# A change to a kernel

A Trainium2 kernel in raw Bass. Each change is traced through the code before it is run; then its result is given, and at the end why.

## The inputs

From the reference program:

~~~python
D_MODEL = 1024
BATCH = 1
SEQ = 256
DEPTH = 2
N_MIXERS = 2
N_CONV_LAYERS = (DEPTH + 1) // 2
N_MLA_LAYERS = DEPTH // 2
N_DENSE_LAYERS = (DEPTH + 1) // 2
N_MOE_LAYERS = DEPTH // 2
CONV_WIDTH = 3
N_HEADS = 8
QK_NOPE_DIM = 128
QK_ROPE_DIM = 64
QK_HEAD_DIM = QK_NOPE_DIM + QK_ROPE_DIM
V_HEAD_DIM = 128
Q_LORA_RANK = 384
KV_LORA_RANK = 256
ROPE_THETA = 10000.0
Q_BLOCK = 128
D_FF_DENSE = 2816
N_EXPERTS = 8
TOP_K = 2
D_FF_EXPERT = 2048
EPS = 1e-6
N_A_LAYERS = (DEPTH + N_MIXERS - 1) // N_MIXERS
N_B_LAYERS = DEPTH // N_MIXERS
ATTN_HEAD_DIM = 128
ATTN_HEADS = D_MODEL // ATTN_HEAD_DIM
MOBA_BLOCK = 256
MOBA_TOPK = 3
Q_CHUNK = 128
SSM_EXPAND = 2
SSM_D_INNER = SSM_EXPAND * D_MODEL
SSM_HEAD_DIM = 64
SSM_HEADS = SSM_D_INNER // SSM_HEAD_DIM
SSM_GROUPS = 8
SSM_HEADS_PER_GROUP = SSM_HEADS // SSM_GROUPS
SSM_STATE = 128
SSM_CONV = 4
SSM_CHUNK = 128
SSM_CONV_DIM = SSM_D_INNER + 2 * SSM_GROUPS * SSM_STATE
D_FF = 2816
_drawn_inputs = setup_inputs
def setup_inputs(seed=0):
    out = dict(first_inputs(seed))
    for name, value in second_inputs(seed + 1).items():
        if name != "x":
            out[name + "_2"] = value
    return out
def setup_inputs(seed=0):
    import zlib
    import numpy as np
    out = dict(_drawn_inputs(seed))
    spreads = {}
    factors = {'mla_q_a_norm': 8.0,
     'mla_kv_a_norm': 5.093,
     'mla_q_norm': 8.0,
     'mla_k_norm': 6.369,
     'attn_q_norm_2': 5.921,
     'attn_k_norm_2': 6.226,
     'ssm_conv_b_2': 3.164,
     'ffn2_norm_2': 5.463,
     'ssm_d_2': 2.784,
     'ssm_norm_2': 10.627}
    for name, (base, spread) in spreads.items():
        noise = np.random.default_rng([zlib.crc32(name.encode()), seed]).standard_normal(out[name].shape)
        drawn = base * np.exp(spread * noise) if base else spread * noise
        out[name] = __import__('jax').numpy.asarray(drawn.astype(out[name].dtype))
    for name, factor in factors.items():
        out[name] = (out[name] * factor).astype(out[name].dtype)
    return out
~~~

## The kernel

This version passes the check below. Parts that the changes do not touch are left out, as marked.

~~~python
import itertools
import numpy as np
import concourse.bass as bass
from concourse import mybir
from concourse.alu_op_type import AluOpType as ALU
from contextlib import ExitStack
F32 = mybir.dt.float32
F32R = mybir.dt.float32r
I32 = mybir.dt.int32
ACT = mybir.ActivationFunctionType
AX = mybir.AxisListType
P = 128
SEQ = 256
NT = SEQ // P
D = 1024
KT = D // P
RAW = 6
SPLIT = 3
# ... lines 19 to 24 left out
HEADS = 8
# ... lines 26 to 43 left out
def program(nc, a, out):
    ctx = ExitStack()
    with ctx:
        def sb(name, shape, dt=F32):
            return ctx.enter_context(nc.sbuf_tensor(name, shape, dt))
        def sem(name):
            return ctx.enter_context(nc.semaphore(name))
# ... lines 51 to 60 left out
        actB_hi = sb("actB_hi", [P, KT, SEQ], F32R)
        actB_lo = sb("actB_lo", [P, KT, SEQ], F32R)
# ... lines 63 to 96 left out
        gu = ctx.enter_context(nc.psum_tensor("gu", [P, 2, 512], F32))
        tp = ctx.enter_context(nc.psum_tensor("tp", [P, 2, 512], F32))
# ... lines 99 to 160 left out
        A, B = (actA_hi, actA_lo), (actB_hi, actB_lo)
# ... lines 162 to 165 left out
        def latent_mixer():
            norm_stage((V_MIX, 8))
            stage("mla", slabs=14, tp=3, hi=3, x=2)
# ... lines 169 to 175 left out
        def state_space_mixer():
            norm_stage((V_MIX2, 8))
            stage("ssm", slabs=33, tp=20, hi=12, x=2)
# ... lines 179 to 184 left out
        ml_k = [area(1920 + 1024 * n, 1024).rearrange("p (t h n) -> p t h n", t=NT, h=4) for n in range(2)]
        ml_v = area(3968, 2048).rearrange("p (t n) -> p t n", t=NT)
        ml_q = [area(6016 + 768 * n, 768).rearrange("p (t h n) -> p t h n", t=NT, h=2) for n in range(2)]
        ml_query_rope = [area(1408 + 256 * n, 256).rearrange("p (t h n) -> p t h n", t=NT, h=2) for n in range(2)]
        ml_key_rope = [area(7552 + 512 * n, 512).rearrange("p (t h n) -> p t h n", t=NT, h=4) for n in range(2)]
        ml_square, lat_square, key_square = area(8576, 1024), [area(8576, 512), area(2944, 768)], area(9088, 128)
# ... lines 191 to 199 left out
        causal_ready, rope_zero = sem("causal_ready"), sem("rope_zero")
        ml_key = area(11904, 128).rearrange("p (t n) -> p t n", t=NT)
# ... lines 202 to 208 stand in the diff
             "tables", "down", "keys", "evac", "squared", "summed", "rstd", "ready", "transposed", "staged", "turned",
             "rstaged", "scores", "bias", "exp", "prob", "probT", "probcopy", "values", "ohi", "olo", "half", "gain")]
# ... lines 211 to 221 left out
        mb_S, mb_T, mb_P = [gu[:, 1], tp[:, 0]], gu[:, 0], tp[:, 1]
        (mb_tables, mb_evac, mb_squared, mb_summed, mb_rstd, mb_ready, mb_transposed, mb_staged, mb_scores, mb_bias, mb_exp,
         mb_prob, mb_probT, mb_probcopy, mb_values, mb_ohi, mb_olo, mb_half) = [sem("mb_" + n) for n in (
             "tables", "evac", "squared", "summed", "rstd", "ready", "transposed", "staged", "scores", "bias", "exp",
# ... lines 226 to 246 left out
        for before, f, after in zip([None] + stages[:-1], stages, stages[1:] + [None]):
# ... lines 248 to 252 left out
        for f, after in zip(stages, stages[3:]):
            f.after_next = after.kind
        for f, after, next_after in zip(stages, stages[1:], stages[2:]):
# ... lines 256 to 273 left out
        def small(n, at=0):
            return silu_g[:, :, :].rearrange("p t n -> p (t n)")[:, at:at + n]
        def small2(n, at=0):
# ... lines 277 to 338 left out
        cum_T, cum_rows = gu[0:2 * SSM_HEADS, 0, 0:SEQ], hT_hi[:, 0:SEQ]
# ... lines 340 to 351 left out
        def mb_before(table, at):
            return sum(g < at for g in table)
# ... lines 354 to 360 stand in the diff
        ML_P = tuple(g + 8 for g in ML_T)
        def ml_bank(c, t):
            return (acc[:, 2 + t], gu[:, t], acc[:, t], acc[:, 2 + t], acc[:, t], acc[:, 2 + t], acc[:, t], acc[:, 2 + t])[c]
        banks_pair = [acc[:, 0:2, :], acc[:, 2:4, :], gu[:, :, :]]
        def banks_pair_of(n):
# ... lines 366 to 410 left out
        def in_pair(kt, odd, base=2):
# ... lines 412 to 445 left out
        def _(pool):
# ... lines 447 to 487 left out
            for f in stages_used:
# ... lines 489 to 560 left out
                elif f.kind == "mla":
# ... lines 562 to 567 left out
                    pool.tensor_scalar(lat_ss[:, 0, :], lat_ss[:, 0, :], 1.0 / Q_RANK, EPS, ALU.mult, ALU.add)
                    pool.drain()
                    pool.tensor_tensor(lat_rstd[:, 0, :], lat_ss[:, 0, :], n_half[:, 0:NT], ALU.pow).then_inc(lat_root, 1)
# ... lines 571 to 576 stand in the diff
                            pool.drain()
                        pool.tensor_tensor(qk_rstd[:, w, at], qk_ss[:, w, at], n_half[:, 0:8 if w else 4], ALU.pow
                                           ).then_inc(ml_rstd, 1)
        @block.scalar
        def _(act):
            def split_hi(base, k, i, per):
# ... lines 583 to 586 left out
                act.activation(whi[:, n0 % SPLIT, 0:w], raw[:, n0 % RAW, 0:w], ACT.Copy).then_inc(slab_hi, 1)
            def ahead(base, k, i=0, per=0):
                if base + k + 2 < total_slabs:
                    split_hi(base, k + 2, i, per)
# ... lines 591 to 597 left out
            def norm_hi(f, bs):
                v, g0 = f.gain
                for b in bs:
                    act.wait_ge(tp_full, f.u0 + b + 1)
                    for j in range(2):
                        r = act.activation(actA_hi[:, 2 * b + j, :], norm_bank(f, b)[:, j * SEQ:(j + 1) * SEQ],
                                           ACT.Copy, scale=col(v, g0 + 2 * b + j))
# ... lines 605 to 625 left out
            def ffn(f, opening=False, rest=False):
                C = f.C
                def t_hi(c, i, ex, to=hT):
                    act.wait_ge(tp_full, f.u0 + c + 1 + 2 * i + C * ex)
                    act.activation(to[0], tp[:, (f.u0 + c) % 2], ACT.Copy).then_inc(tp_hi, 1)
# ... lines 631 to 655 left out
            def first_silu(f):
                act.wait_ge(gu_half, f.c0 + 1)
                act.activation(silu_g[:, 0, :], gu[:, 0, 0:FC], ACT.Silu, scale=n_rstd[:, f.m - 1, 0:1]).then_inc(gu_silu, 1)
                used(act, f.s0, 1)
                act.activation(silu_g[:, 1, :], gu[:, 1, 0:FC], ACT.Silu, scale=n_rstd[:, f.m - 1, 1:2]).then_inc(gu_silu, 1)
            def routed(f):
# ... lines 662 to 670 left out
                def odd_operand():
                    act.drain()
                    act.activation(xg_hi[1], xg_odd, ACT.Copy).then_inc(odd_hi_done, 1)
                def result(e, odd):
                    act.wait_ge(y_stored, 16 * e)
                    act.activation(y_out[odd], acc[:, 0:2, :].rearrange("p b n -> p (b n)"), ACT.Copy).then_inc(yg_hi_done, 1)
# ... lines 677 to 679 left out
                def last_result(n):
# ... lines 681 to 684 left out
                    act.activation(yg_hi[:, 512 * n:512 * n + 512], acc[:, n], ACT.Copy).then_inc(yg_hi_done, 1)
                def at(k, ex, first, last, pair):
# ... lines 687 to 694 left out
                    if kind == "up_b":
                        used(act, f.s0, k, 0, C // 2 * ex)
                        act.activation(silu_g[:, 0, :], gu[:, c % 2, 0:FC], ACT.Silu).then_inc(gu_silu, 2)
                    t = 0 if first and k == 2 else c + 1 if kind == "down" and k != 3 * C - 1 else None
                    if t is not None:
# ... lines 700 to 704 left out
                        act.activation(to[0][:, 0:2 * P], bank[:, 0:2 * P], ACT.Copy).then_inc(tp_hi, 1)
# ... lines 706 to 718 left out
            def mla(f):
                def positions_of(n):
                    return range(ML_AT[n], ML_AT[n] + (6 if n in (5, 6, 8, 9) else 8))
                def down_copied(c):
                    used(act, f.s0, 2 * c + 1)
                    bank, cs = ((gu, slice(Q_RANK, DOWN)), (acc, slice(0, Q_RANK)))[c]
                    for t in range(NT):
                        r = act.activation(mla_dn[:, t, cs], bank[:, t, 0:cs.stop - cs.start], ACT.Copy,
                                           scale=n_rstd[:, f.m - 1, t:t + 1])
                    r.then_inc(ml_down, 1)
                def latent_hi(b):
                    act.wait_ge(tp_full, f.u0 + b + 1)
                    for j in range(2 if b < 2 else 1):
                        kt = 6 + j if b == 0 else 2 * (b - 1) + j
                        v = col(V_KVA, j) if b == 0 else col(V_QA, kt)
                        r = act.activation((actB_hi if b == 0 else actA_hi)[:, kt, :],
                                           tp[:, (f.u0 + b) % 2, j * SEQ:(j + 1) * SEQ], ACT.Copy, scale=v)
# ... lines 736 to 745 left out
                def keys_copied(quad):
                    act.wait_ge(ml_keys, quad + 1)
                    act.wait_ge(lat_root, 1)
                    for t in range(NT):
                        r = act.activation(ml_k[quad][:, t].rearrange("p h n -> p (h n)"), ml_bank(4 * quad, t), ACT.Copy,
# ... lines 751 to 757 stand in the diff
                    used(act, f.s0, 4 + 3 * quad)
                    for t in range(NT):
                        r = act.activation(ml_v[:, t, 512 * quad:512 * (quad + 1)], ml_bank(4 * quad + 1, t), ACT.Copy,
                                           scale=lat_rstd[:, 1, t:t + 1])
                    r.then_inc(ml_evac, 1)
                def queries_copied(pair):
                    quad, odd = pair // 2, pair % 2
                    used(act, f.s0, 5 + 3 * quad + odd)
                    act.wait_ge(lat_root, 2)
                    v = ml_q[odd].rearrange("p t h n -> p t (h n)")
                    for t in range(NT):
# ... lines 769 to 775 stand in the diff
                    act.wait_ge(ml_turned, pair + 1)
                    if pair >= 2:
                        act.wait_ge(ml_scores, 2 * (pair - 1))
                    act.activation(ml_kT[pair % 2], ml_Pb[:, SEQ:], ACT.Copy)
                    for odd in range(2):
                        d = slice(QK_ROPE * odd, QK_ROPE * odd + QK_ROPE)
                        r = act.activation(ml_qT[odd][pair % 2][d], ml_Pb[d, 0:SEQ].rearrange("p (t n) -> p t n", t=NT), ACT.Copy)
                    r.then_inc(ml_rstaged, 1)
                def staged(h):
                    act.wait_ge(ml_transposed, h + 1)
                    if h >= 2:
                        act.wait_ge(ml_scores, h - 1)
                    act.activation(ml_qkT[h % 2][:, 0:SEQ], ml_T[:, 0:SEQ], ACT.Copy, scale=ml_gains[:, 2:3])
                    act.activation(ml_qkT[h % 2][:, SEQ:], ml_T[:, SEQ:], ACT.Copy).then_inc(ml_staged, 1)
                def exponents(h):
# ... lines 791 to 793 left out
                    for t in range(NT):
                        cs = slice(t * P, (2 * t + 1) * P)
                        r = act.activation(ml_p[h % 2][:, cs], ml_S[h % 2][:, cs], ACT.Exp, bias=s_neg[:, h, t:t + 1],
                                           scale=ml_stat(qk_rstd, 0, h, t), accum_out=s_sum[:, h, t:t + 1])
                    r.then_inc(ml_exp, 1)
                def probs_copied(h):
                    act.wait_ge(ml_probT, h + 1)
                    if h >= 3:
                        act.wait_ge(ml_values, h - 2)
# ... lines 803 to 809 stand in the diff
                    for g in positions_of(n):
                        if g == 16:
# ... lines 812 to 818 left out
                            latent_squares(1)
                        if g == 34:
# ... lines 821 to 826 stand in the diff
                            values_copied(0)
                        if g == 46:
# ... lines 829 to 835 left out
                        if g == 66:
                            queries_copied(2)
# ... lines 838 to 854 stand in the diff
                        norm_squares(f.before)
                norm_early(f.after)
            def moba(f):
                def evacuated(c):
# ... lines 859 to 861 left out
                    for t in range(NT):
                        r = act.activation(qkv[:, t, cs], mb_bank(c, t), ACT.Copy, scale=n_rstd[:, f.m - 1, t:t + 1])
# ... lines 864 to 870 left out
                def staged(h):
                    act.wait_ge(mb_transposed, h + 1)
                    if h >= 2:
                        act.wait_ge(mb_scores, h - 1)
                    act.activation(mb_qkT[h % 2], mb_T, ACT.Copy).then_inc(mb_staged, 1)
# ... lines 876 to 884 left out
                def probs_copied(h):
                    act.wait_ge(mb_probT, h + 1)
                    if h >= 5:
                        act.wait_ge(mb_values, h - 4)
                    act.activation(mb_pT[h % 5], mb_P[:, 0:384], ACT.Copy).then_inc(mb_probcopy, 1)
                def values_hi(h):
                    act.wait_ge(mb_values, h + 1)
                    act.activation(actB_hi[:, h, :], mb_T[:, 0:SEQ], ACT.Copy).then_inc(mb_ohi, 1)
# ... lines 893 to 914 left out
            def ssm(f):
# ... lines 916 to 936 left out
                def step_copied(n):
# ... lines 938 to 943 left out
                    act.activation(cb_buf[n % 2], gu[:, 0, 0:P], ACT.Copy).then_inc(sd_cbe, 1)
# ... lines 945 to 954 left out
                def step_state(n):
                    act.wait_ge(sd_y, n + 1)
                    act.activation(state, gu[:, 0, 256:512], ACT.Copy).then_inc(sd_st, 1)
# ... lines 958 to 984 left out
                act.activation(dt_heads, dt_psum, ACT.Copy).then_inc(dt_copied, 1)
                for p in range(16):
# ... lines 987 to 999 left out
                    if p == 8:
                        act.wait_ge(cum_full, 1)
                        act.activation(cum_rows[0:2 * SSM_HEADS], cum_T, ACT.Copy).then_inc(cum_hi, 1)
# ... lines 1003 to 1026 left out
            def tables():
# ... lines 1028 to 1031 left out
                act.activation(router_hi[:, :], router_w[:, :], ACT.Copy).then_inc(router_split, 1)
# ... lines 1033 to 1043 left out
            for f in stages_used[1:]:
# ... lines 1045 to 1049 left out
                elif f.kind == "router":
# ... lines 1051 to 1054 left out
                    act.activation(logits_T, acc[0:EXPERTS, 0, 0:SEQ], ACT.Copy).then_inc(router_copied, 1)
                    act.wait_ge(norm_rstd, f.m)
                    act.activation(rows_hi[:, 0, :], x[:, 0, :], ACT.Copy, scale=n_rstd[:, f.m - 1, 0:1]).then_inc(rows_hi_done, 1)
                    act.wait_ge(router_shift, 1)
                    act.activation(rt[1], rt[0], ACT.Exp).then_inc(router_exp, 1)
                    act.activation(rows_hi[:, 1, :], x[:, 1, :], ACT.Copy, scale=n_rstd[:, f.m - 1, 1:2]).then_inc(rows_hi_done, 1)
# ... lines 1061 to 1068 left out
                elif f.kind == "conv_in":
                    for n in range(12):
                        ahead(f.s0, n)
                        g = n // 3
                        if n % 3 == 0:
                            used(act, f.s0, n)
                            act.activation(cT, banks6[n % 3], ACT.Copy).then_inc(conv_c, 1)
                        if n % 3 == 2:
                            act.wait_ge(conv_g, g + 1)
                            act.activation(actB_hi[:, 2 * g:2 * g + 2, :].rearrange("p b n -> p (b n)"), gT,
                                           ACT.Copy).then_inc(conv_hi, 1)
# ... lines 1080 to 1089 left out
        def _(dve):
            dve.memset(zero_r[:, :].bitcast(F32), 0.0).then_inc(zero_ready, 1)
            def split_lo(base, k, i, per):
# ... lines 1093 to 1095 left out
                dve.tensor_tensor(wlo[:, n0 % SPLIT, 0:w], raw[:, n0 % RAW, 0:w], whi[:, n0 % SPLIT, 0:w].bitcast(F32),
                                  ALU.subtract).then_inc(slab_split, 1)
            def ahead(base, k, i=0, per=0):
                if base + k + 2 < total_slabs:
                    split_lo(base, k + 2, i, per)
# ... lines 1101 to 1147 left out
            def ffn(f, opening=False, rest=False):
                C = f.C
                def t_lo(c, i, ex, to=hT):
                    dve.wait_ge(tp_hi, f.h0 + c + 1 + 2 * i + C * ex)
                    dve.tensor_tensor(to[1], tp[:, (f.u0 + c) % 2], to[0].bitcast(F32),
                                      ALU.subtract).then_inc(tp_read, 1)
# ... lines 1154 to 1187 left out
            def mla(f):
                half = QK_ROPE // 2
                def latent_lo(b):
                    dve.wait_ge(tp_hi, f.h0 + b + 1)
                    hi, lo = B if b == 0 else A
# ... lines 1193 to 1212 left out
                def keys_summed(quad):
                    dve.wait_ge(ml_squared, 3 * quad + 1)
# ... lines 1215 to 1218 left out
                    dve.scalar_tensor_tensor(ss, ss, 1.0 / (QK_NOPE + QK_ROPE),
                                             rope_key_mean[:, :].unsqueeze(2).broadcast_to([P, NT, 4]), ALU.mult, ALU.add
                                             ).then_inc(ml_summed, 1)
# ... lines 1222 to 1227 left out
                def queries_summed(pair):
                    quad, odd = pair // 2, pair % 2
                    dve.wait_ge(ml_squared, 3 * quad + 2 + odd)
                    dve.tensor_reduce(qk_ss[:, 0, 4 * pair:4 * pair + 4],
                                      ml_square[:, 0:768].rearrange("p (g n) -> p g n", n=QK_NOPE + QK_ROPE), AX.X,
                                      ALU.add).then_inc(ml_summed, 1)
                def queries_rotated(pair):
                    quad, odd = pair // 2, pair % 2
                    dve.wait_ge(ml_evac, (3, 4, 7, 8)[pair])
                    rotated(0, ml_q[odd][:, :, :, QK_NOPE:], ml_query_rope[odd], 2).then_inc(ml_ready, 1)
                def maxima(h):
                    dve.wait_ge(ml_scores, h + 1)
                    if h == 0:
                        dve.wait_ge(causal_ready, 1)
                    for t in range(NT):
                        v = ml_S[h % 2][:, t * P:(2 * t + 1) * P]
                        dve.tensor_tensor_reduce(v, v, causal[:, (1 - t) * P:], 1.0, -3e38, ALU.add, ALU.max,
                                                 s_max[:, h, t:t + 1])
                    dve.drain()
                    if h % 2 == 0:
                        dve.wait_ge(ml_rstd, (2, 3, 5, 6)[h // 2])
                    for t in range(NT):
                        r = dve.scalar_tensor_tensor(s_neg[:, h, t:t + 1], s_max[:, h, t:t + 1], -1.0,
                                                     ml_stat(qk_rstd, 0, h, t), ALU.mult, ALU.mult)
                    r.then_inc(ml_bias, 1)
                def normalised(h):
                    dve.wait_ge(ml_exp, h + 1)
                    dve.reciprocal(s_inv[:, h, :], s_sum[:, h, :])
                    dve.drain()
                    for t in range(NT):
                        v = ml_p[h % 2][:, t * P:(2 * t + 1) * P]
                        r = dve.tensor_scalar(v, v, s_inv[:, h, t:t + 1], None, ALU.mult)
# ... lines 1260 to 1267 stand in the diff
                        if g == 21:
                            latent_lo(0)
                        if g == 26:
                            dve.wait_ge(ml_tables, 2)
                            rope_key()
# ... lines 1273 to 1278 stand in the diff
                            keys_scaled(0)
                        if g == 46:
                            queries_rotated(0)
                            queries_summed(0)
                        if g == 52:
                            queries_rotated(1)
# ... lines 1285 to 1307 stand in the diff
                used(dve, f.s0, 13)
                add_half(1, lambda t: acc[:, 2 + t])
            def moba(f):
# ... lines 1311 to 1327 left out
                def rotated(w, quad):
                    v, (by_cos, by_sin) = terms(w, quad)
                    dve.drain()
                    dve.tensor_tensor(v[:, :, :, 0:half], by_cos[:, :, :, 0:half], by_sin[:, :, :, 0:half], ALU.subtract)
# ... lines 1332 to 1340 left out
                def maxima(h):
                    dve.wait_ge(mb_scores, h + 1)
                    if h == 0:
                        dve.wait_ge(causal_ready, 1)
                    for t in range(NT):
                        v = mb_S[h % 2][:, t * P:(2 * t + 1) * P]
                        dve.tensor_tensor_reduce(v, v, causal[:, (1 - t) * P:], 1.0, -3e38, ALU.add, ALU.max,
                                                 s_max[:, h, t:t + 1])
                    dve.drain()
                    if h % 4 == 0:
                        dve.wait_ge(mb_rstd, 2 * (h // 4) + 1)
                    for t in range(NT):
                        r = dve.scalar_tensor_tensor(s_neg[:, h, t:t + 1], s_max[:, h, t:t + 1], -1.0,
                                                     mb_stat(qk_rstd, 0, h, t), ALU.mult, ALU.mult)
                    r.then_inc(mb_bias, 1)
                def normalised(h):
                    dve.wait_ge(mb_exp, h + 1)
                    dve.reciprocal(s_inv[:, h, :], s_sum[:, h, :])
                    dve.drain()
                    for t in range(NT):
                        v = mb_p[:, t * P:(2 * t + 1) * P]
                        r = dve.tensor_scalar(v, v, s_inv[:, h, t:t + 1], None, ALU.mult)
                    r.then_inc(mb_prob, 1)
                def values_lo(h):
                    dve.wait_ge(mb_ohi, h + 1)
                    dve.tensor_tensor(actB_lo[:, h, :], mb_T[:, 0:SEQ], actB_hi[:, h, :].bitcast(F32),
                                      ALU.subtract).then_inc(mb_olo, 1)
# ... lines 1368 to 1443 left out
            def routed(f):
# ... lines 1445 to 1453 left out
                def odd_operand(q):
                    dve.wait_ge(odd_hi_done, q + 1)
                    dve.tensor_tensor(xg_lo[1], xg_odd, xg_hi[1].bitcast(F32), ALU.subtract).then_inc(odd_lo_done, 1)
                def last_result_lo(n):
                    cs = slice(512 * n, 512 * n + 512)
                    dve.wait_ge(yg_hi_done, EXPERTS + n)
                    dve.tensor_tensor(yg_lo[:, cs], acc[:, n], yg_hi[:, cs].bitcast(F32), ALU.subtract).then_inc(yg_lo_done, 1)
# ... lines 1461 to 1465 left out
                def at(k, ex, first, last, pair):
# ... lines 1467 to 1475 left out
                    if kind == "up_b":
                        dve.wait_ge(gu_silu, 2 * (f.c0 + c + 1) + 2 * C * ex)
                        dve.tensor_tensor(h_tok[:, 0, :], gu[:, c % 2, FC:2 * FC], silu_g[:, 0, :], ALU.mult).then_inc(gu_read, 2)
# ... lines 1479 to 1481 left out
                    if t is not None:
                        dve.wait_ge(tp_hi, f.h0 + t + 1 + C * ex)
                        hi, lo = hT_spare if last and t == C - 1 else hT
                        dve.tensor_tensor(lo[:, 0:2 * P], tp[:, (f.u0 + t) % 2, 0:2 * P], hi[:, 0:2 * P].bitcast(F32),
                                          ALU.subtract).then_inc(tp_read, 1)
# ... lines 1487 to 1510 left out
            def router(f):
# ... lines 1512 to 1515 left out
                def rows_low(t):
                    dve.wait_ge(rows_hi_done, t + 1)
                    dve.scalar_tensor_tensor(rows_lo[:, t, :], x[:, t, :], n_rstd[:, f.m - 1, t:t + 1],
                                             rows_hi[:, t, :].bitcast(F32), ALU.mult, ALU.subtract).then_inc(rows_lo_done, 1)
# ... lines 1520 to 1530 left out
                dve.tensor_tensor(shifted, logits, row(mx), ALU.subtract).then_inc(router_shift, 1)
# ... lines 1532 to 1620 left out
            def ssm(f):
# ... lines 1622 to 1701 left out
                for p in range(16):
# ... lines 1703 to 1725 left out
                    elif p == 9:
# ... lines 1727 to 1730 left out
                        dve.tensor_tensor(decay0, gu[:, 1, 64:96], neg_cum[:, 0:32], ALU.add).then_inc(cum_neg, 2)
# ... lines 1732 to 1794 left out
            for f in stages_used[1:]:
# ... lines 1796 to 1808 left out
                elif f.kind == "conv_in":
                    for n in range(12):
# ... lines 1811 to 1827 left out
                        if n % 3 == 2:
# ... lines 1829 to 1834 left out
                            dve.tensor_tensor(actB_lo[:, 2 * g:2 * g + 2, :].rearrange("p b n -> p (b n)"), gT,
                                              actB_hi[:, 2 * g:2 * g + 2, :].rearrange("p b n -> p (b n)").bitcast(F32),
                                              ALU.subtract).then_inc(conv_lo, 1)
# ... lines 1838 to 1851 left out
        def _(pe):
# ... lines 1853 to 1939 left out
            def ffn(f, opening=False, rest=False):
# ... lines 1941 to 1949 left out
                def at(k, i, ex):
# ... lines 1951 to 1979 left out
                    def up(t, kt):
                        ts = slice(t * P, (t + 1) * P)
                        return three(gu[:, t], actA_hi[:, k0 + kt, ts], actA_lo[:, k0 + kt, ts], w[0][:, kt], w[1][:, kt],
# ... lines 1983 to 2005 left out
                    if k == 1:
                        if f.gates is None:
                            pe.wait_ge(x_ready, f.x0)
                        for b in range(4 if f.gates is None else 0):
                            pe.matmul(acc[:, b].rearrange("p (a n) -> p a n", a=4), zero_r[:, :],
# ... lines 2011 to 2021 stand in the diff
                    if mb_before(ML_P, at):
                        pe.wait_ge(ml_probcopy, mb_before(ML_P, at))
                def turned(pair):
                    quad = pair // 2
                    pe.wait_ge(ml_ready, (2, 3, 5, 6)[pair])
                    probs_free(ML_R[pair])
                    for w in range(2):
                        v = ml_key_rope[quad][:, :, 2 * (pair % 2):2 * (pair % 2) + 2] if w else ml_query_rope[pair % 2]
                        for t in range(NT):
                            r = pe.transpose(ml_Pb[:, w * SEQ + t * P:w * SEQ + (t + 1) * P], v[:, t].rearrange("p h n -> p (h n)"),
                                             ident[:, :])
                    r.then_inc(ml_turned, 1)
                def transposed(h):
# ... lines 2035 to 2041 stand in the diff
                            r = pe.transpose(ml_T[:, w * SEQ + t * P:w * SEQ + (t + 1) * P], v, ident[:, :])
                    r.then_inc(ml_transposed, 1)
                def scores(h):
                    pe.wait_ge(ml_rstaged, h // 2 + 1)
                    pe.wait_ge(ml_staged, h + 1)
# ... lines 2047 to 2051 left out
                    for t in range(NT):
                        o = ml_S[h % 2][:, t * P:(2 * t + 1) * P]
# ... lines 2054 to 2056 left out
                def probs(h):
                    pe.wait_ge(ml_prob, h + 1)
                    probs_free(ML_P[h])
                    for b in range(3):
                        r = pe.transpose(ml_Pb[:, b * P:(b + 1) * P], ml_p[h % 2][:, b * P:(b + 1) * P], ident[:, :])
# ... lines 2062 to 2074 stand in the diff
                            turned(pair)
                    for h in range(HEADS):
                        if g == ML_T[h]:
                            transposed(h)
                        if g == ML_T[h] + 2:
                            scores(h)
                        if g == ML_P[h]:
                            probs(h)
                        if g == ML_V[h]:
                            values(h)
                def latents_T(b):
# ... lines 2086 to 2088 left out
                    for j in range(2 if b < 2 else 1):
                        c0 = (3 + j if b == 0 else 2 * (b - 1) + j) * P
                        for t in range(NT):
                            r = pe.transpose(tp[:, u % 2, (2 * j + t) * P:(2 * j + t + 1) * P], mla_dn[:, t, c0:c0 + P], ident[:, :])
                    r.then_inc(tp_full, 1)
                def down(n):
# ... lines 2095 to 2098 left out
                    for j in range(4):
# ... lines 2100 to 2104 left out
                        for t in range(NT):
                            ts = slice(t * P, (t + 1) * P)
                            r = three((gu, acc)[n // 2][:, t, 0:width], actA_hi[:, kt, ts], actA_lo[:, kt, ts], w[0][:, j], w[1][:, j],
# ... lines 2108 to 2112 left out
                def keys_values(n):
                    quad, sl = n // 7, (f.s0 + n) % SPLIT
                    w = [z[:, sl].rearrange("p (k n) -> p k n", k=2) for z in (whi, wlo)]
                    for part in range(2):
                        if quad:
                            pe.wait_ge(ml_evac, 3 + part)
                        else:
                            pe.wait_ge((tp_read, ml_down)[part], (f.u0 + 1, 1)[part])
                        for j in range(2):
                            for t in range(NT):
                                ts, cs = slice(t * P, (t + 1) * P), slice(512 * part, 512 * (part + 1))
                                r = three(ml_bank(4 * quad + part, t), actB_hi[:, 6 + j, ts], actB_lo[:, 6 + j, ts],
# ... lines 2125 to 2132 left out
                def queries(n):
                    pair, sl = n - 5 if n < 7 else n - 6, (f.s0 + n) % SPLIT
                    w = [z[:, sl, 0:1152].rearrange("p (k n) -> p k n", n=384) for z in (whi, wlo)]
                    pe.wait_ge(ml_evac, (0, 1, 5, 6)[pair]) if pair else pe.wait_ge(tp_read, f.u0 + 3)
                    for kt in range(3):
                        for t in range(NT):
                            ts = slice(t * P, (t + 1) * P)
                            r = three(ml_bank(4 * (pair // 2) + 2 + pair % 2, t)[:, 0:384], actA_hi[:, kt, ts], actA_lo[:, kt, ts],
# ... lines 2141 to 2144 left out
                def out_part(n, half):
                    sl = (f.s0 + n) % SPLIT
                    w = [z[:, sl].rearrange("p (k n) -> p k n", k=2) for z in (whi, wlo)]
# ... lines 2148 to 2153 stand in the diff
                                      kt == 0, kt == 7)
                            if j and t:
# ... lines 2156 to 2162 left out
                for n in range(14):
# ... lines 2164 to 2166 left out
                    elif n in (4, 7):
                        keys_values(n)
# ... lines 2169 to 2175 stand in the diff
                            out_part(n, half)
            def moba(f):
                def bank_free(at):
                    pe.wait_ge(mb_staged, mb_before(MB_T, at))
                    if mb_before(MB_V, at):
                        pe.wait_ge(mb_olo, mb_before(MB_V, at))
                def transposed(h):
                    if h % 4 == 0:
                        pe.wait_ge(mb_ready, 2 * (h // 4) + 2)
                    if h:
                        bank_free(MB_T[h])
# ... lines 2187 to 2207 left out
                def values(h):
                    pe.wait_ge(mb_probcopy, h + 1)
                    bank_free(MB_V[h])
                    pT = mb_pT[h % 5]
# ... lines 2212 to 2215 left out
                    pe.matmul(mb_T[:, P:SEQ], v[1], pT[:, SEQ:], start=False, stop=True).then_inc(mb_values, 1)
# ... lines 2217 to 2636 left out
    for a, at, name in ((0, 0, "norm_mix"), (0, 16, "norm_ffn"), (0, 32, "conv_w"), (0, 56, "mla_q_a_norm"),
                        (0, 59, "mla_kv_a_norm"), (0, 61, "ffn1_norm_2"), (0, 77, "mix_norm_2"), (0, 93, "ffn2_norm_2"),
                        (1, 0, "ssm_conv_w_2"), (2, 0, "ssm_conv_b_2"), (2, 32, "ssm_norm_2")):
# ... lines 2640 to 2676 left out
    for quad in range(2):
# ... lines 2678 to 2683 left out
    for w, quad in ((0, 0), (1, 0), (0, 1), (1, 1), (2, 0), (2, 1)):
# ... lines 2685 to 2722 left out
~~~

## The check

Each version is built for the chip and then run in the instruction-level simulator with its race detector on. The run must end, and the outputs must be finite and agree with the reference within bounds. A version can fail by a data race, a semaphore race, a deadlock, NaN or inf, wrong values, a read of memory that it has not written, or a refusal by the build. The simulator fills memory that was never written with NaN and refuses most reads of bytes that still belong to an earlier tile.

## Change 1, to the kernel above

~~~diff
--- before.py
+++ after.py
@@ -202,7 +202,8 @@
         ml_cos, ml_sin = [[area(12032 + 128 * (2 * w + n), 128).rearrange("p (t n) -> p t n", t=NT) for w in range(2)]
                           for n in range(2)]
         ml_qkT = [v[:, :, :].rearrange("p t n -> p (t n)") for v in (h_tok, silu_g)]
-        ml_S, ml_T, ml_Pb = [gu[:, 1], tp[:, 0]], gu[:, 0], tp[:, 1]
+        ml_S, ml_T, ml_Pb = [gu[:, 1], gu[:, 0]], tp[:, 0], tp[:, 1]
+        ml_O = gu[:, :, 3 * P:4 * P]
         (ml_tables, ml_down, ml_keys, ml_evac, ml_squared, ml_summed, ml_rstd, ml_ready, ml_transposed, ml_staged, ml_turned,
          ml_rstaged, ml_scores, ml_bias, ml_exp, ml_prob, ml_probT, ml_probcopy, ml_values, ml_ohi, ml_olo, ml_half,
          ml_gain) = [sem("ml_" + n) for n in (
@@ -354,7 +355,8 @@
         def mb_bank(c, t):
             return gu[:, t] if c == 0 else acc[:, 2 * ((c + 1) % 2) + t]
         ML_AT = [0, 8, 16, 24, 32, 40, 46, 52, 60, 66, 72, 80, 88, 96]
-        ML_SPLIT = (4, 12, 17, 28, 33, 38, 48, 56, 64, 70, 76, 84, 92, 100)
+        ML_SPLIT = (4, 12, 17, 28, 33, 38, 48, 59, 63, 73, 78, 85, 96, 100)
+        ML_SPLIT_LO = (5, 13, 18, 29, 34, 39, 49, 60, 64, 75, 79, 87, 97, 101)
         ML_T = (54, 58, 62, 66, 71, 75, 79, 83)
         ML_R = (53, 60, 71, 77)
         ML_V = (65, 69, 73, 77, 82, 86, 90, 94)
@@ -571,6 +573,12 @@
                     for n in range(6):
                         w, m = (1, n // 3) if n % 3 == 0 else (0, 2 * (n // 3) + n % 3 - 1)
                         at = slice(8 * m, 8 * m + 8) if w else slice(4 * m, 4 * m + 4)
+                        if n >= 3:
+                            pool.wait_ge(ml_evac, (5, 7, 8)[n - 3])
+                            pool.wait_ge(ml_summed, n)
+                            v = ml_k[1] if w else ml_q[n - 4]
+                            v = v.rearrange("p t h n -> p (t h n)")
+                            pool.tensor_tensor(ml_square[:, 0:v.shape[1]], v, v, ALU.mult).then_inc(ml_squared, 1)
                         pool.wait_ge(ml_summed, n + 1)
                         if w == 0:
                             pool.tensor_scalar(qk_ss[:, 0, at], qk_ss[:, 0, at], (QK_NOPE + QK_ROPE) * EPS, None, ALU.add)
@@ -751,7 +759,7 @@
                                            scale=lat_rstd[:, 1, t:t + 1])
                     r.then_inc(ml_evac, 1)
                     if quad:
-                        act.wait_ge(ml_summed, 3)
+                        return
                     act.drain()
                     act.activation(ml_square, ml_k[quad].rearrange("p t h n -> p (t h n)"), ACT.Square).then_inc(ml_squared, 1)
                 def values_copied(quad):
@@ -769,7 +777,9 @@
                         r = act.activation(v[:, t], ml_bank(4 * quad + 2 + odd, t)[:, 0:384], ACT.Copy,
                                            scale=lat_rstd[:, 0, t:t + 1])
                     r.then_inc(ml_evac, 1)
-                    act.wait_ge(ml_summed, 3 * quad + 1 + odd)
+                    if quad:
+                        return
+                    act.wait_ge(ml_summed, 1 + odd)
                     act.drain()
                     act.activation(ml_square[:, 0:768], v.rearrange("p t n -> p (t n)"), ACT.Square).then_inc(ml_squared, 1)
                 def turned_copied(pair):
@@ -803,7 +813,7 @@
                     act.activation(ml_pT[h % 3], ml_Pb[:, 0:384], ACT.Copy).then_inc(ml_probcopy, 1)
                 def values_hi(h):
                     act.wait_ge(ml_values, h + 1)
-                    act.activation(actB_hi[:, h, :], ml_T[:, 0:SEQ], ACT.Copy).then_inc(ml_ohi, 1)
+                    act.activation(actB_hi[:, h, :].rearrange("p (t n) -> p t n", t=NT), ml_O, ACT.Copy).then_inc(ml_ohi, 1)
                 norm_late(f.before)
                 act.wait_ge(ml_tables, 2)
                 for n in range(14):
@@ -821,6 +831,17 @@
                             latent_hi(1)
                         if g == 35:
                             latent_hi(2)
+                        for h in range(HEADS):
+                            if g == ML_V[h] + 1:
+                                values_hi(h)
+                            if g == ML_T[h] + 9:
+                                probs_copied(h)
+                        for pair in range(4):
+                            if g == ML_R[pair]:
+                                turned_copied(pair)
+                        for h in range(HEADS):
+                            if g == ML_T[h]:
+                                staged(h)
                         if g == 36:
                             keys_copied(0)
                         if g == 40:
@@ -838,17 +859,8 @@
                         if g == 72:
                             queries_copied(3)
                         for h in range(HEADS):
-                            if g == ML_T[h]:
-                                staged(h)
                             if g == ML_T[h] + 4:
                                 exponents(h)
-                            if g == ML_T[h] + 9:
-                                probs_copied(h)
-                            if g == ML_V[h] + 1:
-                                values_hi(h)
-                        for pair in range(4):
-                            if g == ML_R[pair]:
-                                turned_copied(pair)
                         if g in ML_SPLIT:
                             ahead(f.s0, ML_SPLIT.index(g))
                     if n == 0:
@@ -1260,8 +1272,8 @@
                     r.then_inc(ml_prob, 1)
                 def values_lo(h):
                     dve.wait_ge(ml_ohi, h + 1)
-                    dve.tensor_tensor(actB_lo[:, h, :], ml_T[:, 0:SEQ], actB_hi[:, h, :].bitcast(F32),
-                                      ALU.subtract).then_inc(ml_olo, 1)
+                    lo, hi = [v[:, h, :].rearrange("p (t n) -> p t n", t=NT) for v in (actB_lo, actB_hi)]
+                    dve.tensor_tensor(lo, ml_O, hi.bitcast(F32), ALU.subtract).then_inc(ml_olo, 1)
                 norm_late(f.before)
                 for n in range(14):
                     for g in range(ML_AT[n], ML_AT[n] + (6 if n in (5, 6, 8, 9) else 8)):
@@ -1273,6 +1285,13 @@
                         if g == 35:
                             latent_lo(1)
                             latent_lo(2)
+                        for h in range(HEADS):
+                            if g == ML_T[h] + 3:
+                                maxima(h)
+                            if g == ML_T[h] + 6:
+                                normalised(h)
+                            if g == ML_V[h] + 2:
+                                values_lo(h)
                         if g == 38:
                             keys_summed(0)
                         if g == 43:
@@ -1285,23 +1304,18 @@
                             queries_summed(1)
                         if g == 59:
                             keys_summed(1)
-                        if g == 65:
+                        if g == 63:
                             keys_scaled(1)
                         if g == 68:
                             queries_rotated(2)
+                        if g == 70:
                             queries_summed(2)
                         if g == 73:
                             queries_rotated(3)
+                        if g == 76:
                             queries_summed(3)
-                        for h in range(HEADS):
-                            if g == ML_T[h] + 3:
-                                maxima(h)
-                            if g == ML_T[h] + 6:
-                                normalised(h)
-                            if g == ML_V[h] + 2:
-                                values_lo(h)
-                        if g - 1 in ML_SPLIT:
-                            ahead(f.s0, ML_SPLIT.index(g - 1))
+                        if g in ML_SPLIT_LO:
+                            ahead(f.s0, ML_SPLIT_LO.index(g))
                 dve.wait_ge(ml_half, 1)
                 add_half(0, lambda t: acc[:, t])
                 norm_early(f.after)
@@ -2011,11 +2025,6 @@
                                       zero_r[:, :].unsqueeze(1).broadcast_to([P, 4, P]), start=True, stop=False)
                 positions(pe, f, at, opening, rest)
             def mla(f):
-                def bank_free(at):
-                    if mb_before(ML_T, at):
-                        pe.wait_ge(ml_staged, mb_before(ML_T, at))
-                    if mb_before(ML_V, at):
-                        pe.wait_ge(ml_olo, mb_before(ML_V, at))
                 def probs_free(at):
                     if mb_before(ML_R, at):
                         pe.wait_ge(ml_rstaged, mb_before(ML_R, at))
@@ -2035,7 +2044,8 @@
                     pe.wait_ge(ml_ready, (2, 3, 5, 6)[h // 2])
                     if h == 0:
                         pe.wait_ge(ml_evac, 2)
-                    bank_free(ML_T[h])
+                    if h:
+                        pe.wait_ge(ml_staged, h)
                     for w in range(2):
                         for t in range(NT):
                             v = ml_k[h // 4][:, t, h % 4] if w else ml_q[(h // 2) % 2][:, t, h % 2, 0:QK_NOPE]
@@ -2062,13 +2072,15 @@
                     r.then_inc(ml_probT, 1)
                 def values(h):
                     pe.wait_ge(ml_probcopy, h + 1)
-                    bank_free(ML_V[h])
+                    if h:
+                        pe.wait_ge(ml_olo, h)
                     pT = ml_pT[h % 3]
                     v = [ml_v[:, t, h * HEAD:(h + 1) * HEAD] for t in range(NT)]
                     if h % 4 == 0:
                         pe.wait_ge(ml_evac, 4 * (h // 4) + 2)
-                    pe.matmul(ml_T[:, 0:SEQ], v[0], pT[:, 0:SEQ], start=True, stop=False)
-                    pe.matmul(ml_T[:, P:SEQ], v[1], pT[:, SEQ:], start=False, stop=True).then_inc(ml_values, 1)
+                    pe.matmul(ml_O[:, 0], v[0], pT[:, 0:P], start=True, stop=True)
+                    pe.matmul(ml_O[:, 1], v[0], pT[:, P:SEQ], start=True, stop=False)
+                    pe.matmul(ml_O[:, 1], v[1], pT[:, SEQ:], start=False, stop=True).then_inc(ml_values, 1)
                 def head_steps(g):
                     for pair in range(4):
                         if g == ML_R[pair]:
@@ -2148,6 +2160,7 @@
                     ns = slice(512 * half, 512 * half + 512)
                     for j in range(2):
                         kt = 2 * (n - 10) + j
+                        pe.wait_ge(ml_olo, kt + 1)
                         for t in range(NT):
                             ts = slice(t * P, (t + 1) * P)
                             r = three(acc[:, 2 * half + t], actB_hi[:, kt, ts], actB_lo[:, kt, ts], w[0][:, j, ns], w[1][:, j, ns],
@@ -2169,7 +2182,6 @@
                     elif n < 10:
                         queries(n)
                     else:
-                        pe.wait_ge(ml_olo, 2 * (n - 9))
                         for half in range(2):
                             if n == 10:
                                 pe.wait_ge(ml_evac, 7 + half)
~~~

### Trace

1. Hunks in order.
- Banks: `ml_S = [gu[:, 1], gu[:, 0]]`, `ml_T = tp[:, 0]`, `ml_Pb` unchanged. New `ml_O = gu[:, :, 384:512]`, which spans both gu banks.
- New `ML_SPLIT` values; new `ML_SPLIT_LO`.
- Pool: squares for n = 3..5, waiting on `ml_evac` and `ml_summed`, incrementing `ml_squared`.
- ACT: quad-1 squares dropped; `values_hi` reads `ml_O`; `values_hi`, `probs_copied`, `turned_copied`, `staged` move to the front of each position.
- DVE: `values_lo` reads `ml_O`; head steps move to the front; `keys_scaled(1)` 65→63, `queries_summed(2)` 70, `queries_summed(3)` 76; split by `ML_SPLIT_LO`.
- PE: `bank_free` replaced by `ml_staged >= h` and `ml_olo >= h`; `values` becomes three matmuls into `ml_O`; `out_part` waits `ml_olo >= kt+1`.

2. Positions. n=5: 40–45, n=6: 46–51, n=7: 52–59, n=8: 60–65, n=9: 66–71, n=10: 72–79, n=11: 80–87, n=12: 88–95, n=13: 96–103. Every entry of both split tables is a visited position.
Per head: transposed T, scores T+2, maxima T+3, exponents T+4, normalised T+6, probs T+8, probs_copied T+9, values V, values_hi V+1, values_lo V+2.
- T = 54, 58, 62, 66, 71, 75, 79, 83
- scores = 56, 60, 64, 68, 73, 77, 81, 85
- V = 65, 69, 73, 77, 82, 86, 90, 94

3. Bytes in gu. Scores write `t*P:(2*t+1)*P`, columns 0:128 and 128:384. `ml_O` takes 384:512, so the bytes are disjoint. Head h's scores sit in gu bank 1 for even h and gu bank 0 for odd h. `values(h)` writes gu[:,0,384:512] once and gu[:,1,384:512] twice. All three matmuls are 128 columns and stay within one bank. `pT[:, 0:128]`, `[128:256]` and `[256:384]` match the 384 columns copied. The first write to each half uses `start=True`, and the three matmuls cover both halves, so all of `ml_O` is written before `ml_values` rises.

4. Written-bits. The Trainium skill, PSUM — Partial Sum Buffer, says a first matmul clears the bits of the whole bank but not the data. The score groups for a head are issued inside `scores(h)`, and the value group for bank 1 is two adjacent matmuls, so no group is open across the other's start. Score data survives. Lines 2047–2051 and 2054–2056 of `scores` are left out.

5. Bank sharing. The same page says two engines on one bank and quadrant collide even at disjoint columns, reads against reads included, so a bank is guarded as a whole. In the old code, `ml_T` (gu[:,0]) held transposes and values under `bank_free`, and the score banks were separate. Now the values share both score banks. Question: is `values(h)` ordered against the readers of scores in gu?
- `values(0)` at 65 waits `ml_probcopy >= 1` and `ml_evac >= 2`.
- ACT raises `ml_probcopy` at 63, after exponents(0) at 58 and exponents(1) at 62.
- `scores(2)` at 64 writes gu[:,1] and raises `ml_scores` to 3.
- DVE `maxima(2)` at 65 waits only `ml_scores >= 3`. It then runs `tensor_tensor_reduce(v, v, ...)`, which reads and writes gu[:,1, 0:384] on all 128 partitions.
- PE goes on from `scores(2)` to `values(0)`, which writes `ml_O[:, 1]` = gu[:,1,384:512].
- No printed wait in `values` names `ml_bias` or `ml_exp`, and `maxima(2)` does not wait on `ml_values`.
PE write and DVE read/write are therefore unordered on bank gu[:,1], and both are released by the end of the same `scores(2)`.

6. Does an intermediate wait close it? For PE to be ordered after maxima(2), it would need a DVE increment from position 65 or later. The latest DVE-raised waits PE has passed by 65 are `ml_prob >= 1` (normalised(0), 60), `ml_ready`, and slab waits. `ML_SPLIT_LO` entries 60 and 64 precede maxima(2) on DVE. How head steps are interleaved into `queries(8)` is left out; the old code's `bank_free` counts assume position order. No printed line closes the gap.

7. The same bank, next accesses.
- ACT `values_hi(0)` at 66 waits `ml_values >= 1` and reads gu banks 0 and 1. DVE `maxima(2)` is not yet known to ACT, because `exponents(2)` comes after `values_hi(0)` in position 66. That is an unordered ACT read against a DVE write on gu[:,1].
- DVE `values_lo(0)` at 67 waits `ml_ohi >= 1` and reads gu[:,1,384:]. ACT's `exponents(2)` follows `values_hi(0)` and reads gu[:,1,0:384], so the two reads are unordered in one bank.
- PE `scores(3)` at 68 writes gu[:,0], with no printed wait on `ml_olo`, while `values_lo(0)` reads gu[:,0,384:].
- Middle trip: at 73, `scores(4)` and `values(2)` both write gu[:,1], then `maxima(4)` (74) and `values_hi(2)` (74) meet there.
- Late trips: `values(5)` at 86 meets `maxima(7)` at 86 on gu[:,0]. `values(7)` at 94 follows all score reads through `ml_probcopy >= 8`.
The conflict recurs on most heads.

8. `ml_T` on tp[:,0]. Only `transposed` writes it and `staged` reads it. `ml_staged >= h` covers the previous read. For h = 0 the earlier tp users are the latent transposes, and `queries(5)` already waited `tp_read >= f.u0 + 3`. That wait orders the bank.
`scores(1)` on gu[:,0] follows `transposed(0)`, which waits `ml_evac >= 2`, the evacuation of `ml_bank(1, t)` = gu. That closes the first use.

9. Pool squares. `ml_evac` counts: keys0 = 1, values0 = 2, q0 = 3, q1 = 4, keys1 = 5, values1 = 6, q2 = 7, q3 = 8, which agrees with (5, 7, 8).
- n=3: w=1, `ml_k[1]`, 1024 columns. n=4: `ml_q[0]`, 768. n=5: `ml_q[1]`, 768. All operands are SBUF, legal for Pool.
- `ml_summed >= n` orders the write after the previous reduce of `ml_square`.
- `ml_squared` gets 1–3 from ACT and 4–6 from Pool. Pool's increments come after `ml_summed >= 3`, which implies `ml_squared >= 3`, so the counts stay unambiguous.
- `keys_scaled(1)` writes `ml_k[1]` after keys_summed(1), hence after the square. `queries_rotated` writes its result to `ml_query_rope`; `rotated` itself is left out.

10. Deadlock check on the moved steps.
- `maxima(4)` (74) needs `ml_rstd >= 5`, from queries_summed(2) at 70, earlier on DVE.
- `maxima(6)` (82) needs 6, from position 76.
- `turned_copied(2)` and `staged(4)` at 71 need `ml_ready >= 5` from 68. `turned(3)` at 77 needs 6 from 73.
- `turned_copied(1)` at 60 needs `ml_ready >= 3` from 52.
- Splits: slab 9 is low-split at 60 and used at 60 or later; slab 11 at 75 against its use from 80 if `ahead` index k feeds slab k+2 (index 9 → slab 11). Index 7 → slab 9, used at 66; index 8 → slab 10 at 64, used at 72. Corrected: index 7 (59/60) feeds slab 9, not a use at 60. Each split precedes its use.
- `out_part` with n=10 waits `ml_olo >= 1, 2` (67, 71); with n=13 it waits `>= 7, 8` (92, 96). These are reachable, and each kt waits for its own head.
No cycle appears in the printed lines.

11. Weighing. Byte-level hazards, semaphore counts and operand legality close. The fault left is the shared gu banks: values and scores of different heads are accessed by PE, ACT and DVE with no order between them. It is first met at position 65, `values(0)` writing gu[:,1] against `maxima(2)`, and is structurally unordered on every schedule. The remaining chance of a pass is that the detector tracks bytes only. The forecast is a PSUM bank conflict, reported as a data race.

Verdict before the run: it fails with a data race (chance of passing: 17 in 100).

### Result

The version failed with a data race.

~~~text
PsumBankConflict: PSUM bank conflict (core 0): DVE READ(gu) and the earlier PE WRITE(gu) both use PSUM bank 5, partitions 0-31, and nothing orders them: the earlier instruction is PE instruction #1828 and engine DVE is only synchronized with PE instructions through #1822.
Prior Instruction I-8362 :  PE Matmult out=[dt.float32@gu_set+896:[[1024, 128], [1, 128]]] in=[dt.float32@big_set+256:[[12800, 128], [1, 128]], dt.float32@big_set+4992:[[12800, 128], [1, 128]]] start_tensor_calc=False stop_tensor_calc=True tile_size=(128, 128) tile_position=(0, 0)  update:S[ml_values]++1
Current Instruction I-4265 : DVE TENSOR_TENSOR_REDUCE_ADD_MAX wait:S[ml_scores]>=3 out=[dt.float32@gu_set+512:[[1024, 128], [1, 128]], dt.float32@s_max_set+4:[[16, 128], [1, 1]]] in=[dt.float32@gu_set+512:[[1024, 128], [1, 128]], dt.float32@big_set+12672:[[12800, 128], [1, 128]], -300000000000000000000000000000000000000, 1] isa_opcode=174 verify=True op_name=TENSOR_TENSOR_REDUCE_ADD_MAX rd1_en=True subdim=0 shape=CustomDveShape.TTSS imm2=0.0 row=1 perf_max=0 stateful=False 
~~~

## Trying a fix

Step 5 found it: PSUM bank 5 is `gu[:, 1]`. The Matmult at `gu_set+896` (512 + 384) is `values(0)` into `ml_O[:, 1]`; the reduce at +512, waiting `ml_scores`>=3, is `maxima(2)`. Values need a bank without score readers: `ml_T`'s, guarded by `bank_free`. This also cures step 7.

~~~diff
--- before.py
+++ after.py
@@ -204,5 +204,5 @@
         ml_qkT = [v[:, :, :].rearrange("p t n -> p (t n)") for v in (h_tok, silu_g)]
         ml_S, ml_T, ml_Pb = [gu[:, 1], gu[:, 0]], tp[:, 0], tp[:, 1]
-        ml_O = gu[:, :, 3 * P:4 * P]
+        ml_O = ml_T[:, 0:SEQ].rearrange("p (t n) -> p t n", t=NT)
         (ml_tables, ml_down, ml_keys, ml_evac, ml_squared, ml_summed, ml_rstd, ml_ready, ml_transposed, ml_staged, ml_turned,
          ml_rstaged, ml_scores, ml_bias, ml_exp, ml_prob, ml_probT, ml_probcopy, ml_values, ml_ohi, ml_olo, ml_half,
@@ -2026,4 +2026,9 @@
                 positions(pe, f, at, opening, rest)
             def mla(f):
+                def bank_free(at):
+                    if mb_before(ML_T, at):
+                        pe.wait_ge(ml_staged, mb_before(ML_T, at))
+                    if mb_before(ML_V, at):
+                        pe.wait_ge(ml_olo, mb_before(ML_V, at))
                 def probs_free(at):
                     if mb_before(ML_R, at):
@@ -2045,6 +2050,5 @@
                     if h == 0:
                         pe.wait_ge(ml_evac, 2)
-                    if h:
-                        pe.wait_ge(ml_staged, h)
+                    bank_free(ML_T[h])
                     for w in range(2):
                         for t in range(NT):
@@ -2073,6 +2077,5 @@
                 def values(h):
                     pe.wait_ge(ml_probcopy, h + 1)
-                    if h:
-                        pe.wait_ge(ml_olo, h)
+                    bank_free(ML_V[h])
                     pT = ml_pT[h % 3]
                     v = [ml_v[:, t, h * HEAD:(h + 1) * HEAD] for t in range(NT)]
~~~

Only scores remain in `gu`; `tp[:, 0]` alternates between transposes and values, each waiting for the other's readers. The new deadlock risk is `transposed(3)` at 66 or `transposed(7)` at 83 waiting for `ml_olo`, but ACT runs `values_hi` before `staged` there, and DVE reaches `values_lo` at 67 and 84 without needing that transpose. The three matmuls keep finished data. Left-out waits in `scores` and the untested Pool squares remain the main risks. Chance of passing: 83 in 100.

The patched version passed the check.

The run confirms that the build, the race detector and the value check accept values in `ml_T`'s bank under `bank_free`, with no deadlock; the patched version was not run on a chip. The patch cures the fault. It gives up the change's separation of values from transposes, so the two share a bank and again wait for each other's readers. The moved head steps and the Pool squares passed only together with it.

## Why change 1 failed

The rule that decides is in the message and in the Trainium skill, PSUM — Partial Sum Buffer: two engines must not use one bank and quadrant at once, even at disjoint columns. By that page a chip raises `PSUM_COLLISION` and can deliver wrong data when the two overlap in time (not run). Before the change, `maxima` needed no order against the values, because they went to `ml_T[:, 0:SEQ]`, a bank without scores.

The trace in hindsight. Step 5 decided it, naming the very pair reported. Steps 4, 6 and 7 rested partly on left-out lines of `scores` and of the PE interleaving, and step 9 on the left-out `rotated`. The message settles step 6: nothing unseen orders this pair. It also settles step 11's doubt, since the detector reported the shared bank although the columns are disjoint. The other pairs in step 7 were not reported, since the run ended at the first one, and the patched version removes them by taking `ml_O` out of `gu`. Its pass also runs the Pool squares of step 9 and the moved steps of step 10, there with the waits of `bank_free` added.

To carry over. When a matmul output is moved into spare columns of a PSUM bank that already holds another tensor, list every engine's reads and writes of that bank and check that a chain of waits orders each cross-engine pair that touches the same 32-partition quadrant; disjoint columns do not separate them.
